# A change to a kernel

A Trainium2 kernel in raw Bass. Each change is traced through the code before it is run; then its result is given, and at the end why.

## The inputs

From the reference program:

~~~python
D_MODEL = 1024
BATCH = 1
SEQ = 512
DEPTH = 2
DEC_BATCH = 1
DEC_SEQ = 64
PAST_LEN = 1024
CHUNK = 64
Q_BLOCK = 128
N_HEADS = 8
QK_NOPE = 64
QK_ROPE = 32
QK_HEAD = QK_NOPE + QK_ROPE
V_HEAD = 64
Q_LORA = 256
KV_LORA = 128
ROPE_THETA = 10000.0
ATTN_WIDTH = N_HEADS * V_HEAD
GMLP_GROUPS = 8
GMLP_GROUP_DIM = 64
GMLP_WIDTH = GMLP_GROUPS * GMLP_GROUP_DIM
GMLP_CHUNK = 128
MIX_WIDTH = ATTN_WIDTH + GMLP_WIDTH
IN_COLS = Q_LORA + KV_LORA + QK_ROPE + 2 * GMLP_WIDTH
SPLITS = (Q_LORA, Q_LORA + KV_LORA, Q_LORA + KV_LORA + QK_ROPE,
          Q_LORA + KV_LORA + QK_ROPE + GMLP_WIDTH)
D_FF = ((-(-8 * D_MODEL // 3) + 255) // 256) * 256
EPS = 1e-6
NEG_INF = -1e30
kernel_name = 'hybrid_mla_gmlp_stream_step'
_drawn_inputs = setup_inputs
def setup_inputs(seed: int = 0) -> dict:
    key = jax.random.key(seed)
    ks = jax.random.split(key, 26)
    def nrm(k, shape, scale):
        return scale * jax.random.normal(k, shape, jnp.float32)
    def gain(k, shape):
        return 1.0 + 0.02 * jax.random.normal(k, shape, jnp.float32)
    return {
        'x_prompt': nrm(ks[0], (BATCH, SEQ, D_MODEL), 1.0),
        'x_sample': nrm(ks[1], (DEC_BATCH, DEC_SEQ, D_MODEL), 1.0),
        'cache_ckv': nrm(ks[2], (DEPTH, DEC_BATCH, PAST_LEN, KV_LORA), 1.0),
        'cache_krope': nrm(ks[3], (DEPTH, DEC_BATCH, PAST_LEN, QK_ROPE), 1.0),
        'g_mix': gain(ks[4], (DEPTH, D_MODEL)),
        'w_in': nrm(ks[5], (DEPTH, D_MODEL, IN_COLS), D_MODEL ** -0.5),
        'g_q_lora': gain(ks[6], (DEPTH, Q_LORA)),
        'w_q_up': nrm(ks[7], (DEPTH, Q_LORA, N_HEADS * QK_HEAD), Q_LORA ** -0.5),
        'g_qn': gain(ks[8], (DEPTH, QK_NOPE)),
        'g_qr': gain(ks[9], (DEPTH, QK_ROPE)),
        'g_kv_lora': gain(ks[10], (DEPTH, KV_LORA)),
        'g_kr': gain(ks[11], (DEPTH, QK_ROPE)),
        'w_kv_up': nrm(ks[12], (DEPTH, KV_LORA, N_HEADS * (QK_NOPE + V_HEAD)), KV_LORA ** -0.5),
        'g_kn': gain(ks[13], (DEPTH, QK_NOPE)),
        'gm_ln_g': gain(ks[14], (DEPTH, GMLP_GROUPS, GMLP_GROUP_DIM)),
        'gm_ln_b': nrm(ks[15], (DEPTH, GMLP_GROUPS, GMLP_GROUP_DIM), 0.02),
        'gm_w_s': nrm(ks[16], (DEPTH, GMLP_GROUPS, GMLP_CHUNK, GMLP_CHUNK), GMLP_CHUNK ** -0.5),
        'gm_b_s': 1.0 + nrm(ks[17], (DEPTH, GMLP_GROUPS, GMLP_CHUNK), 0.1),
        'g_out_att': gain(ks[18], (DEPTH, N_HEADS, V_HEAD)),
        'g_out_gm': gain(ks[19], (DEPTH, GMLP_GROUPS, GMLP_GROUP_DIM)),
        'w_o': nrm(ks[20], (DEPTH, MIX_WIDTH, D_MODEL), MIX_WIDTH ** -0.5),
        'g_ffn': gain(ks[21], (DEPTH, D_MODEL)),
        'w_gate': nrm(ks[22], (DEPTH, D_MODEL, D_FF), D_MODEL ** -0.5),
        'w_up': nrm(ks[23], (DEPTH, D_MODEL, D_FF), D_MODEL ** -0.5),
        'w_down': nrm(ks[24], (DEPTH, D_FF, D_MODEL), D_FF ** -0.5),
    }
def setup_inputs(seed=0):
    import zlib
    import numpy as np
    out = dict(_drawn_inputs(seed))
    spreads = {}
    factors = {'g_q_lora': 3.794,
     'g_qn': 3.848,
     'g_qr': 8.0,
     'g_kr': 2.697,
     'g_kn': 4.231,
     'gm_ln_g': 2.796,
     'gm_ln_b': 2.779,
     'g_out_att': 3.657,
     'g_out_gm': 3.891,
     'g_ffn': 3.585}
    for name, (base, spread) in spreads.items():
        noise = np.random.default_rng([zlib.crc32(name.encode()), seed]).standard_normal(out[name].shape)
        drawn = base * np.exp(spread * noise) if base else spread * noise
        out[name] = __import__('jax').numpy.asarray(drawn.astype(out[name].dtype))
    for name, factor in factors.items():
        out[name] = (out[name] * factor).astype(out[name].dtype)
    return out
~~~

## The kernel

This version passes the check below. Parts that the changes do not touch are left out, as marked.

~~~python
from contextlib import ExitStack
import numpy as np
import concourse.bass as bass
from concourse import mybir
D_MODEL, SEQ, DEC, DEPTH, PAST = 1024, 512, 64, 2, 1024
HEADS, NOPE, ROPE, VDIM = 8, 64, 32, 64
QK = NOPE + ROPE
Q_LORA, KV_LORA = 256, 128
GROUPS, GDIM = 8, 64
WIDTH = GROUPS * GDIM
D_FF = 2816
CHUNK = 64
EPS = 1e-6
SCALE = float(QK) ** -0.5
NEG_INF = -1e30
THETA = 10000.0
P = 128
TOK = SEQ + DEC
HALF = TOK // 2
KT = D_MODEL // P
TILE_AT = [0, 128, 256, 384, TOK - P]
NT = len(TILE_AT)
PT_ = SEQ // P
CACHE_TILES = PAST // P
S_KEYS = PAST + DEC
ALL_KEYS = S_KEYS + SEQ
KV_KR = KV_LORA + ROPE
BLOCK = 2048
# ... lines 29 to 37 left out
G_MIX, G_FFN, G_QL, G_BS, G_OUT = 0, 16, 32, 36, 52
G_QN, G_KN = 68, 70
G_BS_S = 72
G_ROWS = 88
class Unit:
    def __init__(self, n, done, before, freed):
        self.n, self.bank, self.done, self.before, self.freed = n, n % 8, done, before, freed
class Ring:
# ... lines 46 to 49 left out
    def add(self, sem, with_last=False):
        if not with_last:
            self.values[sem] = self.values.get(sem, 0) + 1
        self.done += 1
        u = Unit(len(self.units), self.done, self.before(), (sem, self.values[sem]))
        self.units.append(u)
        return u
    def skip(self):
        self.units.append(Unit(len(self.units), self.done, None, self.before()))
    def repeat(self, first, times):
        body = self.units[first:]
        size = len(body)
        sem = body[0].freed[0]
        assert size % 8 == 0 and all(u.freed[0] == sem for u in body)
        per = len({u.freed[1] for u in body})
        for t in range(1, times):
            for u in body:
                self.units.append(Unit(len(self.units), u.done + size * t, self.before(),
                                       (sem, u.freed[1] + per * t)))
        self.done += size * (times - 1)
        self.values[sem] += per * (times - 1)
        for j, u in enumerate(body):
            steady = self.units[first + size + j].before
            u.before = (sem, steady[1] - per)
# ... lines 74 to 96 left out
S_TILES, P_TILES = prep_tiles()
PREPS = len(S_TILES) + len(P_TILES)
SPREADS = CACHE_TILES + PT_
S_SPANS = [(0, 512), (512, 512), (1024, 64)]
S_TRANS = [(0, 4), (4, 4), (8, 1)]
HEAD_PAIRS = HEADS // 2
# ... lines 103 to 120 stand in the diff
        L["q"] = [[ring.add("qlat_out") for _ in range(2)] for _ in range(2)]
        slots.used(w[0], L["q"][-1][-1])
        L["ss1"] = ring.add("sumsq_out")
        L["kv"] = [ring.add("kv_out") for _ in range(NT)]
# ... lines 125 to 154 left out
        for n in range(HEAD_PAIRS + 2):
# ... lines 156 to 159 left out
            if 1 <= n <= HEAD_PAIRS:
                steps[n - 1]["t"] = [ring.add("pt_dve"), ring.add("pt_act"), ring.add("pt_dve")]
            if n >= 2:
                steps[n - 2]["o"] = ring.add("o_out")
        prep(L["p_preps"], P_TILES, range(2, len(P_TILES) + 2))
# ... lines 165 to 177 stand in the diff
            ring.skip()
        L["wo"] = [[ring.add("wo_added", with_last=h > 0) for h in range(2)] for _ in range(KT)]
        for j, n in enumerate(L["w_o"]):
            slots.used(n, L["wo"][2 * j + 1][1])
# ... lines 182 to 189 left out
        def down_units(n):
            out = [[ring.add("ffn_out", with_last=h > 0) for h in range(2)] for _ in range(KT)]
            slots.used(n, out[-1][1])
            return out
        L["ffn_in"] = [slots.load() for _ in range(2)]
# ... lines 195 to 202 stand in the diff
        L["body"] = [(pair_units(n[3 * s]), down_units(n[3 * s + 1]), pair_units(n[3 * s + 2]))
                     for s in range(2)]
        size, per = L["body_size"], L["body_per"] = ring.repeat(first, BODIES)
# ... lines 206 to 208 left out
        L["last_u"] = [ring.units[u[0].n + size * (BODIES - 1)] for u in L["body"][1][2]]
        L["last_slot"] = slots.load()
        L["last"] = down_units(L["last_slot"])
        plan.append(L)
# ... lines 213 to 219 stand in the diff
        def place(name, shape, dtype, at):
            size = 4 * int(np.prod(shape[1:]))
            place_at[name] = (at, at + size)
            assert at % 32 == 0 and at + size <= nc.sbuf_top, (name, at, size)
            return nc.alloc_sbuf_tensor_at(name, shape, dtype, offset=at)
        at = -(-nc.sbuf_base // 32) * 32
# ... lines 226 to 255 left out
        rb = place("rb", [P, TOK], F32, at + 4 * TOK)
        at += 8 * TOK
        ug = place("ug", [P, NT, WIDTH], F32, at)
# ... lines 259 to 279 left out
        wide_g = place("wide_g", [P, NT * WIDTH], F32, at - 24 * HEADS * QK)
        wide_o = place("wide_o", [P, 2, WIDTH], F32, at - 24 * HEADS * QK + 4 * NT * WIDTH)
        p_sb = place("p_sb", [P, 2, S_KEYS], F32, at)
# ... lines 283 to 302 left out
        gT = place("gT", [P, G_ROWS], F32, at)
        at += 4 * G_ROWS
        gq = place("gq", [P, 8], F32, at)
        at += 32
        ident = place("ident", [P, P], F32, at)
        g_in = place("g_in", [P, P], F32, at + 512)
# ... lines 309 to 319 left out
        r_tok = place("r_tok", [P, 8], F32, at)
        at += 32
        r_q = place("r_q", [P, 8], F32, at)
# ... lines 323 to 330 stand in the diff
        at += 64
        ps = sems.enter_context(nc.psum_tensor("ps", [P, 8, 512], F32))
        S = {}
        def sem(name):
            S[name] = sems.enter_context(nc.semaphore(name))
            return S[name]
        full = sem("full")
# ... lines 338 to 344 stand in the diff
        hi_split, lo_split = sem("hi_split"), sem("lo_split")
        gq_ready = sem("gq_ready")
        hs_hi_done, hs_lo_done = sem("hs_hi_done"), sem("hs_lo_done")
        squared, summed = sem("squared"), sem("summed")
        ms_ready, rs_ready = sem("ms_ready"), sem("rs_ready")
        r_ready, rq_ready = sem("r_ready"), sem("rq_ready")
        ckv_normed, kr_turned = sem("ckv_normed"), sem("kr_turned")
        v_centred, v_squared, vn_done = sem("v_centred"), sem("v_squared"), sem("vn_done")
        sq_free, tile_normed, kr_spread = sem("sq_free"), sem("tile_normed"), sem("kr_spread")
        nm_ready, wsT_masked = sem("nm_ready"), sem("wsT_masked")
        gm_squared, gm_normed = sem("gm_squared"), sem("gm_normed")
        o_squared, o_normed = sem("o_squared"), sem("o_normed")
        m_hi, m_lo = sem("m_hi"), sem("m_lo")
        silu_done, gate_done = sem("silu_done"), sem("gate_done")
        act_hi_done, act_lo_done = sem("act_hi_done"), sem("act_lo_done")
        dve_chain, pool_chain = sem("dve_chain"), sem("pool_chain")
        rows_stored, v_stored, y_stored = sem("rows_stored"), sem("v_stored"), sem("y_stored")
        def bank(u, rows=slice(0, P), cols=512):
            return ps[rows, u.bank, 0:cols]
# ... lines 364 to 376 left out
        def emptied(eng, u):
            eng.wait_ge(S[u.freed[0]], u.freed[1])
        def filled(eng, u):
            eng.wait_ge(full, u.done)
        block = sems.enter_context(nc.Block())
        @block.sync
        def _(sp):
# ... lines 384 to 395 left out
            def small(l):
                if l:
                    sp.wait_ge(m_lo, l)
                loads = [(ws_in[:, :, :], a["gm_w_s"][l].rearrange("g i j -> i g j")),
# ... lines 400 to 453 left out
        def _(pool):
# ... lines 455 to 487 left out
            for l, L in enumerate(plan):
# ... lines 489 to 513 left out
                def prep(t):
# ... lines 515 to 519 left out
                    if tile != CACHE_TILES:
                        if seq >= 4:
                            filled(pool, L["preps"][seq - 4]["turn"][1])
                        src = cache_kr[:, tile, :] if tile < CACHE_TILES else kr_n[:, tile - CACHE_TILES - 1, :]
# ... lines 524 to 552 left out
                def scale_gate(no, f):
                    pool.wait_ge(silu_done, no)
                    pool.tensor_tensor(gate[:, f, :], gate[:, f, :], rb[:, :], ALU.mult).then_inc(gate_done, 1)
# ... lines 556 to 572 left out
        def _(act):
            def w_high(n, size=BLOCK):
                k = slots.raw[n]
                act.wait_ge(raw_loaded[n % 2], 16 * (n // 2 + 1))
                if k >= 2:
                    filled(act, slots.last[raw_of[k - 2]])
                act.activation(w_hi[:, k % 2, 0:size], raw[:, n % 2, 0:size], ACT.Copy).then_inc(hi_split, 1)
            act.wait_ge(g_zeroed, 1)
            loads = [(row, slice(0, P), a[name].rearrange("l (k p) -> (l k) p", p=P))
                     for row, name in ((G_MIX, "g_mix"), (G_FFN, "g_ffn"), (G_QL, "g_q_lora"))]
            loads.append((G_BS, slice(0, P), a["gm_b_s"].rearrange("l g i -> (l g) i")))
            loads.append((G_BS_S, slice(DEC, P), a["gm_b_s"][:, :, 0:DEC].rearrange("l g i -> (l g) i")))
            for l in range(DEPTH):
# ... lines 586 to 598 stand in the diff
                               ACT.Copy).then_inc(S["x_turned_act"], 1)
            def high_part(k, gcol):
                act.activation(hs_hi[:, k, :], xT[:, k, :], ACT.Copy, scale=gT[:, gcol + k:gcol + k + 1]
                               ).then_inc(hs_hi_done, 1)
            def square(m, k):
                if k >= 2:
# ... lines 605 to 613 stand in the diff
                    if l:
                        emptied(act, plan[l - 1]["last"][k][0])
                    high_part(k, G_MIX + KT * l)
                    square(2 * l, k)
                w_high(L["w_in"][1], KT * KV_KR)
                def prep_first(t):
                    seq, tile = t["seq"], t["tile"]
                    if seq >= 2 or l:
                        act.wait_ge(sq_free, PREPS * l + seq - 1)
# ... lines 623 to 626 left out
                    if t["what"] == "q":
                        if seq == 0:
                            act.wait_ge(rq_ready, l + 1)
                        elif L["preps"][seq - 2]["what"] == "q":
                            act.wait_ge(tile_normed, PREPS * l + seq - 1)
                        for e, u in enumerate(t["up"]):
                            filled(act, u)
                            src = bank(u, cols=4 * QK).rearrange("p (h c) -> p h c", c=QK)
                            act.activation(sq[:, seq % 2, 4 * e:4 * e + 4, :], src, ACT.Square,
                                           scale=r_q[:, tile:tile + 1])
                            act.activation(tm[:, seq % 4, 4 * e:4 * e + 4, :], src, ACT.Copy,
                                           scale=r_q[:, tile:tile + 1]).then_inc(S["qz_out"], 1)
                        return
                    uk, uv = t["up"]
                    rows = slice(0, key_tile(tile)[1])
                    src = bank(uk, rows).rearrange("p (h c) -> p h c", c=NOPE)
                    filled(act, uk)
                    act.activation(sq[rows, seq % 2, :, 0:NOPE], src, ACT.Square)
                    act.activation(tm[rows, seq % 4, :, 0:NOPE], src, ACT.Copy).then_inc(S["k_out"], 1)
                    filled(act, uv)
                    dst = v_s[rows, tile, :] if tile <= CACHE_TILES else v_p[:, tile - CACHE_TILES - 1, :]
                    act.activation(dst, bank(uv, rows), ACT.Copy).then_inc(S["v_out"], 1)
                def prep_turned(t):
                    tile, u = t["tile"], t["turn"][1]
                    filled(act, u)
                    src = ps[0:QK, u.bank, :].rearrange("p (h c) -> p h c", h=4)
                    if t["what"] == "q":
                        act.wait_ge(gq_ready, 2)
                        scale = gq[0:QK, l:l + 1]
                        if tile == PT_:
                            dst, src = qT_s[:, 4:8, :], src[:, :, DEC:P]
                        else:
                            dst = qT_p[:, 4:8, tile * P:(tile + 1) * P]
                    else:
                        scale = 1.0
                        c, w = key_tile(tile)
                        src = src[:, :, 0:w]
# ... lines 664 to 673 left out
                for m in range(2):
                    for h in range(2):
                        u = L["q"][m][h]
                        filled(act, u)
                        cols = slice(h * HALF, (h + 1) * HALF)
                        act.activation(gate[:, m, cols], bank(u, cols=HALF), ACT.Square)
                        act.activation(qlatT[:, m, cols], bank(u, cols=HALF), ACT.Copy,
                                       scale=gT[:, G_QL + 2 * l + m:G_QL + 2 * l + m + 1]).then_inc(S["qlat_out"], 1)
# ... lines 682 to 684 left out
                for j, (name, dst) in enumerate((("v0", gv), ("v1", gv), ("u0", ug), ("u1", ug))):
# ... lines 686 to 690 left out
                    for t in range(NT):
                        u = L[name][t]
                        filled(act, u)
                        act.activation(dst[:, t, (j % 2) * COLS:(j % 2 + 1) * COLS], bank(u, cols=COLS),
                                       ACT.Gelu_apprx_tanh, scale=r_tok[:, t:t + 1]).then_inc(S["gelu_out"], 1)
# ... lines 696 to 714 left out
                def sample_pt(n):
# ... lines 716 to 719 left out
                    act.activation(pT[:, n % 2, 4:8, :], bank(u).rearrange("p (j c) -> p j c", j=4),
                                   ACT.Copy).then_inc(S["pt_act"], 1)
                for n, st in enumerate(L["s_steps"]):
                    act.wait_ge(nm_ready, STEPS * l + n + 1)
# ... lines 724 to 742 stand in the diff
                    else:
                        last = max(m for m, step in enumerate(P_STEPS) if step[0] == g - 1)
                        emptied(act, L["p_steps"][last]["o"])
# ... lines 746 to 750 left out
                def prompt_pt(m):
                    if m % 2:
                        return
                    i, _, nh = P_STEPS[m]
                    u = L["p_steps"][m]["t"]
                    filled(act, u)
                    if m >= 2:
                        filled(act, L["p_steps"][m - 2]["o"])
                    w = nh * (i + 1)
                    act.activation(pT[:, 0, 0:w, :], bank(u, cols=w * P).rearrange("p (j c) -> p j c", j=w),
                                   ACT.Copy).then_inc(S["pt_act"], 1)
                for m, (i, _, nh) in enumerate(P_STEPS):
                    st = L["p_steps"][m]
                    act.wait_ge(nm_ready, STEPS * l + HEAD_PAIRS + m + 1)
                    if m >= 2:
                        filled(act, L["p_steps"][m - 2]["t"])
# ... lines 767 to 779 stand in the diff
                    if k == KT:
                        emptied(act, L["mt"][KT])
                        act.activation(hs_hi[:, :, SEQ:TOK], ms_sb[:, :, :], ACT.Copy).then_inc(m_hi, 1)
# ... lines 783 to 786 left out
                    act.activation(hs_hi[:, k, 0:SEQ], bank(u), ACT.Copy, scale=gT[:, g:g + 1]).then_inc(m_hi, 1)
# ... lines 788 to 806 left out
                with act.Fori(0, BODIES) as i:
                    def high(n):
                        k = slots.raw[n]
                        act.wait_ge(raw_loaded[n % 2], i * 48 + 16 * (n // 2 + 1))
                        act.wait_ge(full, i * size + (slots.last[raw_of[k - 2] + 6].done - size))
# ... lines 812 to 824 left out
            for t in range(NT):
                u = y_units[t][1]
                rows = slice(0, P if t < PT_ else DEC)
                filled(act, u)
                act.activation(x_tm[rows, t, WIDTH:2 * WIDTH], bank(u, rows), ACT.Copy).then_inc(S["y_act"], 1)
        @block.vector
        def _(dve):
# ... lines 832 to 836 left out
            def root(l, name, n, rows, scale, ins_in=None):
                src = ms[rows, 0:n] if ins_in is None else ins_in
                dve.tensor_scalar(ms[rows, 0:n], src, scale, EPS, ALU.mult, ALU.add).then_inc(ms_ready, 1)
                dve.wait_ge(rs_ready, root_no(l, name))
            def low(dst, src, gain, hi):
# ... lines 842 to 859 stand in the diff
            def r_by_token(l, name, u, no):
                filled(dve, u)
                dve.tensor_scalar(ms[:, 0:NT], bank(u, cols=NT), 1.0 / D_MODEL, EPS, ALU.mult, ALU.add
# ... lines 863 to 866 left out
                dve.tensor_copy(r_tok[:, 0:NT], rs[:, 0:NT]).then_inc(r_ready, 1)
                dve.wait_ge(r_ready, no)
            for l, L in enumerate(plan):
# ... lines 870 to 888 left out
                dve.wait_ge(layer_loaded, 16 * SMALL * (l + 1))
# ... lines 890 to 935 left out
                def prep_asked(t):
# ... lines 937 to 948 left out
                    rows = slice(0, key_tile(tile)[1])
# ... lines 950 to 958 left out
                def prep_normed(t):
                    seq, tile = t["seq"], t["tile"]
                    nope, rope = prep_cols(t)
                    rows = slice(0, P if t["what"] == "q" else key_tile(tile)[1])
# ... lines 963 to 978 left out
                def prep_turned(t):
                    tile, u = t["tile"], t["turn"][0]
                    filled(dve, u)
                    src = ps[0:QK, u.bank, :].rearrange("p (h c) -> p h c", h=4)
                    if t["what"] == "q":
                        if tile == PT_:
                            dst, src = qT_s[:, 0:4, :], src[:, :, DEC:P]
# ... lines 986 to 988 left out
                    else:
                        c, w = key_tile(tile)
                        src = src[:, :, 0:w]
# ... lines 992 to 1002 left out
                def v_affine(n):
                    row = {3: 0, 6: 1}.get(n)
# ... lines 1005 to 1031 left out
                for n in range(HEAD_PAIRS + 2):
                    if n >= HEAD_PAIRS:
                        preps_run(L["p_preps"], [n - HEAD_PAIRS])
                    if n < HEAD_PAIRS:
                        st = L["s_steps"][n]
                        for e, ((c, w), u) in enumerate(zip(S_SPANS, st["s"])):
                            filled(dve, u)
# ... lines 1039 to 1045 stand in the diff
                            u = L["s_steps"][m]["t"][j]
                            filled(dve, u)
                            if m >= 2 and not j:
                                filled(dve, L["s_steps"][m - 2]["o"])
                            first, count = S_TRANS[j]
                            rows = slice(0, P if j < 2 else DEC)
                            dve.tensor_copy(pT[rows, m % 2, first:first + count, :],
                                            bank(u, rows, count * P).rearrange("p (j c) -> p j c", j=count)
                                            ).then_inc(S["pt_dve"], 1)
                    if n >= 2:
# ... lines 1056 to 1061 left out
                        dve.tensor_scalar(o_s[:, m, :], bank(u, cols=VDIM), linv[:, m % 2, 0:1], None, ALU.mult
                                          ).then_inc(S["o_out"], 1)
# ... lines 1064 to 1074 left out
                    dve.tensor_tensor(o, o, rs[:, part_cols(g)].unsqueeze(2).to_broadcast([P, n, VDIM]), ALU.mult
                                      ).then_inc(o_normed, 1)
                def gm_asked():
                    dve.wait_ge(gm_squared, l + 1)
# ... lines 1079 to 1085 stand in the diff
                        w = (i + 1) * P
                        sc = ps[:, u.bank, 0:nh * w].rearrange("p (h c) -> p h c", h=nh)
                        filled(dve, u)
# ... lines 1089 to 1097 stand in the diff
                        if m >= 2:
                            filled(dve, L["p_steps"][m - 2]["o"])
# ... lines 1100 to 1107 stand in the diff
                        u = L["p_steps"][m]["o"]
                        filled(dve, u)
                        c = i * WIDTH + h0 * VDIM
                        dve.tensor_tensor(o_tm[:, c:c + nh * VDIM].rearrange("p (h d) -> p h d", h=nh),
                                          bank(u, cols=nh * VDIM).rearrange("p (h d) -> p h d", h=nh),
                                          linv[:, m % 2, 0:nh].unsqueeze(2).to_broadcast([P, nh, VDIM]), ALU.mult
                                          ).then_inc(S["o_out"], 1)
# ... lines 1115 to 1122 left out
                for j, k in enumerate(MERGED):
# ... lines 1124 to 1136 left out
                    low(hs_lo[:, k, 0:SEQ], bank(u), gT[:, g:g + 1], hs_hi[:, k, 0:SEQ]).then_inc(S["merged_out"], 1)
# ... lines 1138 to 1147 left out
                dve.tensor_copy(rb[:, 0:SEQ], bank(L["rb"][0])).then_inc(S["rb_out"], 1)
                filled(dve, L["rb"][1])
                dve.tensor_copy(rb[:, SEQ:TOK], ps[:, L["rb"][1].bank, DEC:P]).then_inc(S["rb_out"], 1)
# ... lines 1151 to 1163 left out
                def down(units, off, first=0):
                    for m, u in enumerate(units):
                        dve.wait_ge(full, off[0] + u[1].done)
# ... lines 1167 to 1188 left out
            for t in range(NT):
                u = y_units[t][0]
                rows = slice(0, P if t < PT_ else DEC)
                filled(dve, u)
                dve.tensor_copy(x_tm[rows, t, 0:WIDTH], bank(u, rows)).then_inc(S["y_dve"], 1)
        @block.tensor
        def _(pe):
            def free(u):
                if u.before:
                    pe.wait_ge(S[u.before[0]], u.before[1])
            def split_ready(n):
                pe.wait_ge(lo_split, slots.raw[n] + 1)
# ... lines 1201 to 1209 stand in the diff
                    for j in range(4):
                        c = (4 * e + j) * P
                        if t < PT_:
                            ins = turn(ps[:, u.bank, j * P:(j + 1) * P], x_tm[:, t, c:c + P], P)
                        else:
# ... lines 1215 to 1220 stand in the diff
                for k in range(KT):
                    w = slice(k * cols, (k + 1) * cols)
                    x_hi, x_lo = hs_hi[:, k, c:c + P], hs_lo[:, k, c:c + P]
# ... lines 1224 to 1228 left out
            def by_feature(units, k_w, at, step, count, x_hi, x_lo, ready=None, order=None):
                order = order or range(count)
                for k in order:
# ... lines 1232 to 1236 left out
                    for h, u in enumerate(units):
                        cols = slice(h * HALF, (h + 1) * HALF)
                        pe.matmul(bank(u, cols=HALF), hi, x_hi[:, k, cols], start=first, stop=False)
                        pe.matmul(bank(u, cols=HALF), hi, x_lo[:, k, cols], start=False, stop=False)
                    for h, u in enumerate(units):
                        cols = slice(h * HALF, (h + 1) * HALF)
                        ins = pe.matmul(bank(u, cols=HALF), lo, x_hi[:, k, cols], start=False, stop=last)
                        if last:
                            ins.then_inc(full, 1)
            def sums_by_token(u, tiles, dst_cols=1):
# ... lines 1247 to 1251 left out
                ins.then_inc(full, 1)
            for l, L in enumerate(plan):
# ... lines 1254 to 1259 left out
                for m in range(2):
                    for u in L["q"][m]:
                        free(u)
                    by_feature(L["q"][m], slots.raw[L["w_in"][0]] % 2, m * P, COLS, KT, hs_hi, hs_lo,
                               ready=lambda k: pe.wait_ge(hs_lo_done, 2 * l * KT + k + 1))
# ... lines 1265 to 1356 left out
                for n in range(HEAD_PAIRS + 2):
                    if n >= HEAD_PAIRS:
                        preps_run(L["p_preps"], [n - HEAD_PAIRS])
                    if n < HEAD_PAIRS:
                        for (c, w), u in zip(S_SPANS, L["s_steps"][n]["s"]):
# ... lines 1362 to 1365 left out
                            ins.then_inc(full, 1)
                    if 1 <= n <= HEAD_PAIRS:
                        m = n - 1
                        emptied(pe, L["s_steps"][m]["s"][-1])
                        for (first, count), u in zip(S_TRANS, L["s_steps"][m]["t"]):
# ... lines 1371 to 1375 left out
                            ins.then_inc(full, 1)
                    if n >= 2:
# ... lines 1378 to 1389 left out
                                                start=(j == 0), stop=(j == CACHE_TILES))
                        ins.then_inc(full, 1)
                preps_run(L["p_preps"], range(2, len(P_TILES) + 2))
# ... lines 1393 to 1399 stand in the diff
                        w = (i + 1) * P
                        free(u)
                        for e in range(nh):
# ... lines 1403 to 1410 stand in the diff
                        free(u)
# ... lines 1412 to 1419 stand in the diff
                        free(u)
                        for e in range(nh):
                            for j in range(i + 1):
# ... lines 1423 to 1425 left out
                        ins.then_inc(full, 1)
                pe.wait_ge(gm_normed, l + 1)
                for k in MERGED:
# ... lines 1429 to 1432 left out
                    elif k == KT:
# ... lines 1434 to 1443 left out
                        ins.then_inc(full, 1)
                        continue
                    for t in range(PT_):
                        src = o_tm[:, t * WIDTH + k * P:t * WIDTH + (k + 1) * P] if k < 4 else ug[:, t, (k - 4) * P:(k - 3) * P]
                        ins = turn(ps[:, u.bank, t * P:(t + 1) * P], src, P)
                    ins.then_inc(full, 1)
                pe.wait_ge(m_lo, l + 1)
                for j, n in enumerate(L["w_o"]):
                    split_ready(n)
                    for e in range(2):
                        units = L["wo"][2 * j + e]
                        for u in units:
                            free(u)
                        by_feature(units, slots.raw[n] % 2, e * P, COLS, KT, hs_hi, hs_lo, order=MERGED[1:],
                                   ready=None if j or e else lambda k: emptied(pe, L["mt"][k]))
# ... lines 1459 to 1481 stand in the diff
                    for u in L["u0f"][f]:
                        free(u)
                    by_feature(L["u0f"][f], slots.raw[n] % 2, f * P, COLS, KT, hs_hi, hs_lo)
# ... lines 1485 to 1487 left out
                with pe.Fori(0, BODIES) as i:
                    for s in range(2):
                        for j, groups in enumerate(L["body"][s]):
                            n = n0 + 3 * s + j
                            pe.wait_ge(lo_split, i * 6 + (slots.raw[n] + 1))
# ... lines 1493 to 1508 left out
            for t in range(NT):
                w = P if t < PT_ else DEC
                for e, u in enumerate(y_units[t]):
# ... lines 1512 to 1514 left out
                    ins.then_inc(full, 1)
# ... lines 1516 to 1533 left out
~~~

## The check

Each version is built for the chip and then run in the instruction-level simulator with its race detector on. The run must end, and the outputs must be finite and agree with the reference within bounds. A version can fail by a data race, a semaphore race, a deadlock, NaN or inf, wrong values, a read of memory that it has not written, or a refusal by the build. The simulator fills memory that was never written with NaN and refuses most reads of bytes that still belong to an earlier tile.

## Change 1, to the kernel above

~~~diff
--- before.py
+++ after.py
@@ -103,18 +103,20 @@
 P_STEPS = [(i, h, n) for i, n in ((0, 4), (1, 2), (2, 1), (3, 1)) for h in range(0, HEADS, n)]
 STEPS = HEAD_PAIRS + len(P_STEPS)
 O_PARTS = [(PT_ * WIDTH, HEAD_PAIRS)] + [(i * WIDTH, HEADS) for i in range(PT_)]
-O_SQUARED, O_ASKED, O_APPLIED = (0, 4, 8, 16), (0, 5, 9, 17), (4, 11, 13, 20)
-GM_ASKED = 2
+O_SQUARED, O_ASKED, O_APPLIED = (1, 5, 9, 17), (1, 6, 10, 18), (4, 12, 14, 21)
+GM_ASKED = 3
 MERGED = [KT, 4, 5, 6, 7, 0, 1, 2, 3]
-SMALL, GAIN_LOADS = 8, 11
+SMALL, EARLY_GAINS, LATE_GAINS = 8, 3, 8
 ROOTS = (["r1", "kv", "q", "ln"] + [f"b{n}" for n in range(PREPS)]
          + ["o0", "gm", "o1", "o2", "o3", "o4", "r2"])
 def root_no(l, name):
     return l * len(ROOTS) + ROOTS.index(name) + 1
 def build_plan():
     ring, slots, plan = Ring(), Slots(), []
-    gains = ring.add("gains_turned")
-    xt = [[ring.add("x_turned_dve"), ring.add("x_turned_act")] for _ in range(NT)]
+    xt = [[ring.add("x_turned_dve"), ring.add("x_turned_act")] for _ in range(PT_)]
+    gains = [ring.add("gains_turned")]
+    xt.append([ring.add("x_turned_dve"), ring.add("x_turned_act")])
+    gains.append(ring.add("gains_turned"))
     for l in range(DEPTH):
         L = {}
         L["w_in"] = w = [slots.load() for _ in range(6)]
@@ -165,13 +167,13 @@
         slots.used(L["wq"], L["p_preps"][-3]["up"][1])
         slots.used(L["wkv"], L["p_preps"][-1]["up"][1])
         L["p_steps"] = steps = [{} for _ in P_STEPS]
-        for n in range(len(P_STEPS) + 2):
+        for n in range(len(P_STEPS) + 3):
             if n < len(P_STEPS):
                 steps[n]["s"] = ring.add("s_exp")
-            if 1 <= n <= len(P_STEPS):
-                steps[n - 1]["t"] = ring.add("pt_act" if (n - 1) % 2 == 0 else "pt_dve")
-            if n >= 2:
-                steps[n - 2]["o"] = ring.add("o_out")
+            if 2 <= n < len(P_STEPS) + 2:
+                steps[n - 2]["t"] = ring.add("pt_act" if n % 2 == 0 else "pt_dve")
+            if n >= 3:
+                steps[n - 3]["o"] = ring.add("o_out")
         L["mt"] = {k: ring.add("merged_out") for k in MERGED}
         L["w_o"] = [slots.load() for _ in range(4)]
         if len(ring.units) % 2:
@@ -195,8 +197,8 @@
         def sums():
             L["ss2"] = ring.add("sumsq_out")
             ring.skip()
+            L["rb"] = [ring.add("rb_out") for _ in range(2)]
         L["g0"] = pair_units(L["ffn_in"][0], between=sums)
-        L["rb"] = [ring.add("rb_out") for _ in range(2)]
         L["u0f"] = pair_units(L["ffn_in"][1])
         first = len(ring.units)
         L["body_slots"] = n = [slots.load() for _ in range(6)]
@@ -213,7 +215,7 @@
     y = [[ring.add("y_dve"), ring.add("y_act")] for _ in range(NT)]
     return ring, slots, gains, xt, plan, y
 def trunk(nc, a, out):
-    ring, slots, gains_unit, xt_units, plan, y_units = build_plan()
+    ring, slots, gains_units, xt_units, plan, y_units = build_plan()
     sems = ExitStack()
     with sems:
         place_at = {}
@@ -323,8 +325,8 @@
         at += 32
         mx = place("mx", [P, 8], F32, at)
         at += 32
-        nm = place("nm", [P, 2, 8], F32, at)
-        at += 64
+        nm = place("nm", [P, 4, 8], F32, at)
+        at += 128
         lsum = place("lsum", [P, 4, 8], F32, at)
         at += 128
         linv = place("linv", [P, 2, 8], F32, at)
@@ -338,7 +340,7 @@
         for name in ring.values:
             sem(name)
         g_zeroed, ident_ready, const_ready = sem("g_zeroed"), sem("ident_ready"), sem("const_ready")
-        gains_loaded, trig_loaded = sem("gains_loaded"), sem("trig_loaded")
+        gains_loaded, trig_loaded = [sem("early_gains_loaded"), sem("late_gains_loaded")], sem("trig_loaded")
         x_loaded = [sem(f"x_loaded{t}") for t in range(NT)]
         raw_loaded = [sem(f"raw_loaded{s}") for s in range(2)]
         layer_loaded = sem("layer_loaded")
@@ -586,13 +588,15 @@
                 for j, name in enumerate(("g_out_att", "g_out_gm")):
                     loads.append((G_OUT + 8 * l + 4 * j, slice(0, P), a[name][l].rearrange("(k e) d -> k (e d)", e=2)))
             loads += [(G_QN, slice(0, NOPE), a["g_qn"]), (G_KN, slice(0, NOPE), a["g_kn"])]
-            assert len(loads) == GAIN_LOADS
-            for row, cols, src in loads:
-                act.dma_start(g_in[row:row + src.shape[0], cols], src).then_inc(gains_loaded, 16)
+            assert len(loads) == EARLY_GAINS + LATE_GAINS
+            for j, (row, cols, src) in enumerate(loads):
+                act.dma_start(g_in[row:row + src.shape[0], cols], src).then_inc(gains_loaded[j >= EARLY_GAINS], 16)
             for t, c in enumerate(TILE_AT):
                 act.dma_start(trig[:, t, :], a["trig"][c:c + P, :]).then_inc(trig_loaded, 16)
             for t in range(NT):
                 u = xt_units[t][1]
+                if t == PT_:
+                    w_high(plan[0]["w_in"][0])
                 filled(act, u)
                 w = P if t < PT_ else DEC
                 act.activation(xT[:, 4:8, t * P:t * P + w], bank(u).rearrange("p (k c) -> p k c", k=4)[:, :, 0:w],
@@ -605,9 +609,10 @@
                     act.wait_ge(summed, m * KT + k - 1)
                 act.activation(gate[:, k % 2, :], xT[:, k, :], ACT.Square).then_inc(squared, 1)
             for l, L in enumerate(plan):
-                w_high(L["w_in"][0])
+                if l:
+                    w_high(L["w_in"][0])
                 if l == 0:
-                    emptied(act, gains_unit)
+                    emptied(act, gains_units[0])
                     emptied(act, xt_units[-1][0])
                     emptied(act, xt_units[-1][1])
                 for k in range(KT):
@@ -724,19 +729,19 @@
                     if n >= 2:
                         filled(act, L["s_steps"][n - 2]["t"][-1])
                     for e, ((c, w), u) in enumerate(zip(S_SPANS, st["s"])):
-                        act.activation(p_sb[:, n % 2, c:c + w], bank(u, cols=w), ACT.Exp, bias=nm[:, n % 2, 0:1],
+                        act.activation(p_sb[:, n % 2, c:c + w], bank(u, cols=w), ACT.Exp, bias=nm[:, n % 4, 0:1],
                                        scale=SCALE, accum_out=lsum[:, n % 4, e:e + 1]).then_inc(S["s_exp"], 1)
                     if n >= 1:
                         sample_pt(n - 1)
                 preps_run(L["p_preps"], [0])
                 sample_pt(HEAD_PAIRS - 1)
                 preps_run(L["p_preps"], range(1, len(P_TILES) + 2))
-                w_high(L["w_o"][0])
-                w_high(L["w_o"][1])
-                filled(act, L["p_preps"][-1]["turn"][1])
-                act.wait_ge(tile_normed, PREPS * (l + 1))
-                emptied(act, L["mix"][-1])
-                act.activation(wide_g[:, :], ug[:, :, :].rearrange("p t c -> p (t c)"), ACT.Square).then_inc(gm_squared, 1)
+                def gm_square():
+                    filled(act, L["p_preps"][-1]["turn"][1])
+                    act.wait_ge(tile_normed, PREPS * (l + 1))
+                    emptied(act, L["mix"][-1])
+                    act.activation(wide_g[:, :], ug[:, :, :].rearrange("p t c -> p (t c)"), ACT.Square
+                                   ).then_inc(gm_squared, 1)
                 def part_square(g):
                     if g == 0:
                         emptied(act, L["s_steps"][-1]["o"])
@@ -767,13 +772,18 @@
                     w = (i + 1) * P
                     for e in range(nh):
                         ins = act.activation(p_sb[:, m % 2, e * w:(e + 1) * w], ps[:, st["s"].bank, e * w:(e + 1) * w],
-                                             ACT.Exp, bias=nm[:, m % 2, e:e + 1], scale=SCALE,
+                                             ACT.Exp, bias=nm[:, m % 4, e:e + 1], scale=SCALE,
                                              accum_out=lsum[:, m % 4, e:e + 1])
                     ins.then_inc(S["s_exp"], 1)
-                    if m >= 1:
-                        prompt_pt(m - 1)
+                    if m >= 2:
+                        prompt_pt(m - 2)
+                    if m == 0:
+                        gm_square()
                     if m in O_SQUARED:
                         part_square(O_SQUARED.index(m))
+                    if m in (7, 11):
+                        w_high(L["w_o"][m > 7])
+                prompt_pt(len(P_STEPS) - 2)
                 prompt_pt(len(P_STEPS) - 1)
                 part_square(PT_)
                 for k in MERGED:
@@ -842,18 +852,23 @@
                 return dve.scalar_tensor_tensor(out=dst, in0=src, scalar=gain, in1=hi.bitcast(F32), op0=ALU.mult,
                                                 op1=ALU.subtract)
             ALL = slice(0, P)
-            filled(dve, gains_unit)
-            dve.tensor_copy(gT[:, :], bank(gains_unit, cols=G_ROWS)).then_inc(S["gains_turned"], 1)
-            emptied(dve, gains_unit)
-            dve.wait_ge(const_ready, 1)
-            dve.tensor_tensor(gq[0:NOPE, 0:DEPTH], gT[0:NOPE, G_QN:G_QN + DEPTH], gT[0:NOPE, G_KN:G_KN + DEPTH],
-                              ALU.mult).then_inc(gq_ready, 2)
+            def gains(j, c0, c1):
+                u = gains_units[j]
+                filled(dve, u)
+                dve.tensor_copy(gT[:, c0:c1], bank(u)[:, c0:c1]).then_inc(S["gains_turned"], 1)
             for t in range(NT):
                 u = xt_units[t][0]
+                if t == PT_:
+                    gains(0, 0, G_BS)
                 filled(dve, u)
                 w = P if t < PT_ else DEC
                 dve.tensor_copy(xT[:, 0:4, t * P:t * P + w], bank(u).rearrange("p (k c) -> p k c", k=4)[:, :, 0:w]
                                 ).then_inc(S["x_turned_dve"], 1)
+            gains(1, G_BS, G_ROWS)
+            emptied(dve, gains_units[1])
+            dve.wait_ge(const_ready, 1)
+            dve.tensor_tensor(gq[0:NOPE, 0:DEPTH], gT[0:NOPE, G_QN:G_QN + DEPTH], gT[0:NOPE, G_KN:G_KN + DEPTH],
+                              ALU.mult).then_inc(gq_ready, 2)
             def low_part(m, k, gcol):
                 dve.wait_ge(hs_hi_done, m * KT + k + 1)
                 low(hs_lo[:, k, :], xT[:, k, :], gT[:, gcol + k:gcol + k + 1], hs_hi[:, k, :]).then_inc(hs_lo_done, 1)
@@ -1039,7 +1054,7 @@
                             ins = dve.tensor_reduce(mx[:, e:e + 1], bank(u, cols=w), AX.X, ALU.max)
                         link(ins)
                         link(dve.tensor_reduce(mx[:, 3:4], mx[:, 0:3], AX.X, ALU.max))
-                        dve.tensor_scalar(nm[:, n % 2, 0:1], mx[:, 3:4], -SCALE, None, ALU.mult).then_inc(nm_ready, 1)
+                        dve.tensor_scalar(nm[:, n % 4, 0:1], mx[:, 3:4], -SCALE, None, ALU.mult).then_inc(nm_ready, 1)
                     if 1 <= n <= HEAD_PAIRS:
                         m = n - 1
                         for j in (0, 2):
@@ -1079,7 +1094,7 @@
                     n = NT * GROUPS
                     link(dve.tensor_reduce(ms[:, 0:n], wide_g[:, :].rearrange("p (n d) -> p n d", d=GDIM), AX.X, ALU.add))
                     dve.tensor_scalar(ms[:, 0:n], ms[:, 0:n], 1.0 / GDIM, EPS, ALU.mult, ALU.add).then_inc(ms_ready, 1)
-                for n in range(len(P_STEPS) + 2):
+                for n in range(len(P_STEPS) + 3):
                     if n < len(P_STEPS):
                         i, _, nh = P_STEPS[n]
                         u = L["p_steps"][n]["s"]
@@ -1089,9 +1104,9 @@
                         link(dve.memset(ps[0:CHUNK, u.bank, 0:nh * w].rearrange("p (h c) -> p h c", h=nh)[:, :, w - CHUNK:w],
                                         NEG_INF))
                         link(dve.tensor_reduce(mx[:, 0:nh], sc, AX.X, ALU.max))
-                        dve.tensor_scalar(nm[:, n % 2, 0:nh], mx[:, 0:nh], -SCALE, None, ALU.mult).then_inc(nm_ready, 1)
-                    if 1 <= n <= len(P_STEPS) and (n - 1) % 2:
-                        m = n - 1
+                        dve.tensor_scalar(nm[:, n % 4, 0:nh], mx[:, 0:nh], -SCALE, None, ALU.mult).then_inc(nm_ready, 1)
+                    if 2 <= n < len(P_STEPS) + 2 and n % 2:
+                        m = n - 2
                         i, _, nh = P_STEPS[m]
                         u = L["p_steps"][m]["t"]
                         filled(dve, u)
@@ -1100,8 +1115,8 @@
                         w = nh * (i + 1)
                         dve.tensor_copy(pT[:, 1, 0:w, :], bank(u, cols=w * P).rearrange("p (j c) -> p j c", j=w)
                                         ).then_inc(S["pt_dve"], 1)
-                    if n >= 2:
-                        m = n - 2
+                    if n >= 3:
+                        m = n - 3
                         i, h0, nh = P_STEPS[m]
                         emptied(dve, L["p_steps"][m]["s"])
                         link(dve.reciprocal(linv[:, m % 2, 0:nh], lsum[:, m % 4, 0:nh]))
@@ -1201,9 +1216,14 @@
             def turn(dst, src, n):
                 return pe.transpose(dst, src, ident[0:n, 0:n])
             pe.wait_ge(ident_ready, 1)
-            pe.wait_ge(gains_loaded, 16 * GAIN_LOADS)
-            turn(bank(gains_unit, cols=P), g_in[:, :], P).then_inc(full, 1)
+            def gains(j, rows, loads):
+                free(gains_units[j])
+                pe.wait_ge(g_zeroed, 1)
+                pe.wait_ge(gains_loaded[j], 16 * loads)
+                turn(bank(gains_units[j], cols=rows), g_in[0:rows, :], rows).then_inc(full, 1)
             for t in range(NT):
+                if t == PT_:
+                    gains(0, G_BS, EARLY_GAINS)
                 pe.wait_ge(x_loaded[t], 16)
                 for e, u in enumerate(xt_units[t]):
                     free(u)
@@ -1215,6 +1235,7 @@
                             ins = pe.transpose(ps[:, u.bank, j * P:j * P + DEC], x_tm[DEC:P, t, c:c + P],
                                                ident[DEC:P, DEC:P])
                     ins.then_inc(full, 1)
+            gains(1, P, LATE_GAINS)
             pe.wait_ge(const_ready, 1)
             def by_token(u, t, k_w, n, cols):
                 c = TILE_AT[t]
@@ -1393,7 +1414,7 @@
                 emptied(pe, L["p_preps"][-1]["turn"][0])
                 emptied(pe, L["p_preps"][-1]["turn"][1])
                 emptied(pe, L["p_preps"][-1]["up"][1])
-                for n in range(len(P_STEPS) + 2):
+                for n in range(len(P_STEPS) + 3):
                     if n < len(P_STEPS):
                         i, h0, nh = P_STEPS[n]
                         u = L["p_steps"][n]["s"]
@@ -1403,8 +1424,8 @@
                             ins = pe.matmul(ps[:, u.bank, e * w:(e + 1) * w], qT_p[:, h0 + e, i * P:(i + 1) * P],
                                             kT_p[:, h0 + e, 0:w], start=True, stop=True)
                         ins.then_inc(full, 1)
-                    if 1 <= n <= len(P_STEPS):
-                        m = n - 1
+                    if 2 <= n < len(P_STEPS) + 2:
+                        m = n - 2
                         i, h0, nh = P_STEPS[m]
                         emptied(pe, L["p_steps"][m]["s"])
                         u = L["p_steps"][m]["t"]
@@ -1412,8 +1433,8 @@
                         for e in range(nh * (i + 1)):
                             ins = turn(ps[:, u.bank, e * P:(e + 1) * P], p_sb[:, m % 2, e * P:(e + 1) * P], P)
                         ins.then_inc(full, 1)
-                    if n >= 2:
-                        m = n - 2
+                    if n >= 3:
+                        m = n - 3
                         i, h0, nh = P_STEPS[m]
                         emptied(pe, L["p_steps"][m]["t"])
                         u = L["p_steps"][m]["o"]
@@ -1459,23 +1480,27 @@
                 def gate_or_up(pair, k_w):
                     for f in range(2):
                         by_feature(pair[f], k_w, f * P, COLS, KT, hs_hi, hs_lo)
+                def r_along_columns(k):
+                    if k != KT // 2 + 1:
+                        return
+                    pe.wait_ge(r_ready, 2 * l + 2)
+                    for j, u in enumerate(L["rb"]):
+                        free(u)
+                        for t in (range(PT_) if j == 0 else [PT_]):
+                            ins = pe.matmul(ps[:, u.bank, (t % PT_) * P:(t % PT_ + 1) * P],
+                                            r_tok[:, t:t + 1].to_broadcast([P, P]), ident[:, :], start=True, stop=True)
+                        ins.then_inc(full, 1)
                 n = L["ffn_in"][0]
                 split_ready(n)
                 for f in range(2):
                     for u in L["g0"][f]:
                         free(u)
                     by_feature(L["g0"][f], slots.raw[n] % 2, f * P, COLS, KT, hs_hi, hs_lo,
-                               ready=lambda k: pe.wait_ge(hs_lo_done, (2 * l + 1) * KT + k + 1))
+                               ready=r_along_columns if f else
+                               lambda k: pe.wait_ge(hs_lo_done, (2 * l + 1) * KT + k + 1))
                     if f == 0:
                         pe.wait_ge(summed, (2 * l + 2) * KT)
                         sums_by_token(L["ss2"], [sumsq])
-                pe.wait_ge(r_ready, 2 * l + 2)
-                for j, u in enumerate(L["rb"]):
-                    free(u)
-                    for t in (range(PT_) if j == 0 else [PT_]):
-                        ins = pe.matmul(ps[:, u.bank, (t % PT_) * P:(t % PT_ + 1) * P],
-                                        r_tok[:, t:t + 1].to_broadcast([P, P]), ident[:, :], start=True, stop=True)
-                    ins.then_inc(full, 1)
                 n = L["ffn_in"][1]
                 split_ready(n)
                 for f in range(2):
~~~

### Trace

1. The diff in order.
- Constants: `O_SQUARED`, `O_ASKED`, `O_APPLIED` (except its 4) and `GM_ASKED` move one step later; gain loads split 3 + 8.
- Plan: units xt0..3, gains, xt4, gains; `p_steps` take t at n-2 and o at n-3; `rb` moves inside `sums`.
- Memory: `nm` gets 4 slots, 64 bytes more.
- Semaphores: `gains_loaded` becomes a pair.
- ACT: first `w_high` moves before the last x tile; `gm_square` to m = 0; `w_high` of `w_o[0]`, `w_o[1]` to m = 7 and 11; `prompt_pt` lags by two.
- DVE: two `gains` copies, later t and o, `nm` mod 4.
- PE: two gain transposes, later t and o, `rb` matmuls inside the second half of `g0`.

2. Gains loads. The first three sources fill rows 0..15, 16..31 and 32..35, exactly `G_BS` = 36 rows. The rest are 2 + 4 + 2 = 8. PE waits 48 on the early semaphore, 128 on the late one. Could late DMAs race the early transpose? They write rows from 36 up, while `g_in[0:rows, :]` reads rows 0..35. The second transpose reads all 128 rows after both waits, and `pe.wait_ge(g_zeroed, 1)` covers the zeroed bytes.

3. Ring order at the start. xt0..3 take units 0..7, gains 0 is unit 8 in bank 0, xt4 is units 9 and 10, gains 1 is unit 11 in bank 3. PE increments `full` in that order: 8, then 9, 10, 11, 12. Reused banks 0..3 are each preceded by `free`. The first transpose has a [36, 128] source, `ident[0:36, 0:36]`, and a [128, 36] output in PSUM. DVE copies columns 0:36, then 36:88; all 88 `gT` columns are written.

4. Does ACT read `gT` unwritten? `emptied(act, gains_units[0])` covers `G_MIX`, `G_FFN` and `G_QL`, all below 36. Late columns are used after DVE has passed `emptied(dve, gains_units[1])`, so later DVE increments carry that order. The same wait guards the `gq` product, since the Trainium skill's VectorE page says same-engine read-after-write needs a semaphore.

5. Early `w_high(plan[0]["w_in"][0])`. It is still the first split, `if l:` prevents a second, and it waits for its raw load. Counts on `hi_split` keep their order.

6. Prompt pipeline counts. `P_STEPS` has 2 + 4 + 8 + 8 = 22 entries; loops run n = 0..24. At n = 0: s0. n = 2: s2, t0. n = 3: s3, t1, o0. n = 12: s12, t10, o9. n = 22: t20, o19. n = 23: t21, o20. n = 24: o21. PE issues in the plan's order. The parity test `n % 2` is that of m = n-2, so even t goes to ACT and odd to DVE. ACT's loop reaches `prompt_pt(19)`; the two trailing calls do 20 and 21.

7. Can the deeper pipeline overwrite `lsum`? Exp m writes slot m mod 4, last used by step m-4. DVE reads that slot at n = m-1, before its `nm` of n = m, which exp m awaits through `nm_ready`. For m = 4, slot 0 is read at n = 3. The chain holds with no slack to spare.

8. `nm` slot n mod 4 is rewritten at n. DVE handled step n-4 at n-1 after `emptied(dve, L["p_steps"][m]["s"])`, so its exp has ended. With two slots this lag would have raced; four close it. Sample steps 0..3 are retired before prompt step 0.

9. `p_sb` and `pT`. Exp m waits t(m-2) full before reusing its half. PE does s(m), then t(m-2), which needs only exp(m-2), so no cycle forms. Copy of t(m) waits o(m-2), which PE issues at n = m+1, earlier than t(m) at m+2.

10. Bank reuse in steady state, three units per n: s(n) follows t(n-5), t(n-2) follows o(n-6), o(n-3) follows s(n-2). The tightest needs exp(n-2), whose inputs PE supplied by n-2. At the tail, t21 follows s20 and o21 follows o17. Both are already drainable.

11. Part squares. g = 1 at m = 5 needs o(1), finished by DVE at n = 4; g = 2 at m = 9 needs o(5) at n = 8; g = 3 at m = 17 needs o(13) at n = 16. Each is available before ACT's step. Asking part 0 at n = 1 against its square at m = 1 keeps the former 0/0 relation, so its place in the DVE loop is no new cycle.

12. `gm_square` overlays prep buffers through `wide_g`. All three waits moved with it, and `part_square(0)`, writing the neighbouring `wide_o`, follows at m = 1. Exp 0 now precedes it but writes `p_sb`, which starts at `at`, beyond both. `GM_ASKED` = 3 comes after.

13. The moved `w_high` calls: index False is 0 at m = 7, True is 1 at m = 11, so order stays. Could the low split hold up roots that DVE needs at n = 4, while ACT awaits DVE? The engine order of `lo_split` and `rs_ready` is in left-out lines; nothing printed shows that cycle. PE asks for these weights only after the prompt loop.

14. `rb` in FFN. Relative to g0 f0 at n and n+1, `ss2` is n+2, the skip n+3, `rb` n+4 and n+5, g0 f1 n+6 and n+7. PE emits `rb` in f = 1 at k = 5, before g0 f1's final increments, so `full` matches. Banks differ, so `start=True` clears no open g0 sum; the PSUM page confines the clear to one bank. The dropped `hs_lo_done` wait in f = 1 was already met in f = 0. `r_ready` follows from `ss2`, emitted before f = 1; the root's producer is left out, but no printed line makes it depend on g0 f1.

15. Ring parity. Unit count before the layers goes from 11 to 12; `if len(ring.units) % 2` restores an even start for `wo`, and moving `rb` adds an even pair before g0 f1. Body size is unchanged. `nm` at 128 bytes keeps 32-byte alignment; the SBUF total cannot be formed, with growth of 64 bytes.

16. Weighing. The riskiest new access is exp m reusing `lsum[:, m % 4]`, closed by `nm_ready` after the DVE read at m-1. The remaining doubt is a deadlock through the unseen order of weight splits and roots. No printed line gives a fault, so a pass is forecast.

Verdict before the run: it passes the check (chance of passing: 77 in 100).

### Result

The version passed the check.

## Why change 1 passed

A near version failed with a data race:

~~~text
PsumBankConflict: PSUM bank conflict (core 0): PE WRITE(ps) and the earlier DVE READ(ps) both use PSUM bank 0, partitions 0-31, and nothing orders them: the earlier instruction is DVE instruction #1 and engine PE is only synchronized with DVE instructions through #0.
Prior Instruction I-2014 : DVE TensorCopy wait:S[full]>=1 out=[dt.float32@xT_49_set:[[4608, 128], [576, 4], [1, 128]]] in=[dt.float32@ps_set:[[4096, 128], [1, 512]]]  update:S[x_turned_dve]++1
[cut]
~~~

From that version to this one:

~~~diff
--- before.py
+++ after.py
@@ -1218,4 +1218,5 @@
             pe.wait_ge(ident_ready, 1)
             def gains(j, rows, loads):
+                free(gains_units[j])
                 pe.wait_ge(g_zeroed, 1)
                 pe.wait_ge(gains_loaded[j], 16 * loads)
~~~

It could most easily break at the early gain transpose. The gains used to be unit 0, the first user of a bank. Now four x tiles take units 0 to 7, so `gains_units[0]` is unit 8, with `n % 8` = 0: the bank that x tile 0's first unit filled and DVE copies out with `.then_inc(S["x_turned_dve"], 1)`.

`free(gains_units[j])` keeps it right by running `pe.wait_ge(S[u.before[0]], u.before[1])`. The computation of `before` is in left-out lines; the previous user's release is `x_turned_dve` at 1.

The near version differs only by that line. `g_zeroed` and `gains_loaded` say nothing of bank 0's reader. Its message names the earlier read, I-2014, a copy into `xT` that waits `full` >= 1 and raises `x_turned_dve`, and says PE is synchronized with DVE only through #0. The PE instruction is cut from the message, but the missing line stands before the two gain transposes alone, and only the first of them writes bank 0.

The deciding rule is in message and skill alike: the Trainium skill's PSUM page says a TensorE write and a VectorE read of one bank and quadrant collide, and the hardware does not arbitrate. The late transpose, unit 11 in bank 3, needs the same line against ACT's copy of x tile 1 (not run alone).

The trace in hindsight. Step 3 decided it: it placed gains 0 in bank 0 and gains 1 in bank 3, and closed both with `free`. Recounted: 36 early rows; 3 + 8 loads; 22 prompt steps and n = 0..24; predecessors t(n-5), o(n-6), s(n-2); tail s20 and o17; 11 to 12 units.

Step 16 ranked the `lsum` reuse as riskiest; the near run shows the bank reuse failing instead. Steps 11, 13 and 14 rest partly on left-out lines: the place of the part-0 ask, the order of `lo_split` and `rs_ready`, the producer of the root. The pass settles step 13's deadlock doubt, in the simulator, and step 15's SBUF total, by the `nc.sbuf_top` assert in `place`. Step 8's race with two `nm` slots was not run.

To carry over. When a change moves a PSUM write from the first use of a bank to a later place in a ring, recompute its bank and check that the writing engine waits for the copy that reads the bank's previous contents; here the waits on the operand's loads did not order that.
